# A change to a kernel

A Trainium2 kernel in Tile. Each change is traced through the code before it is run; then its result is given, and at the end why.

## The reference

~~~python
import jax, jax.numpy as jnp
from jax import lax
import numpy as np
D_MODEL = 1024
BATCH = 1
SEQ = 512
DEPTH = 1
GDN_HEADS = 8
GDN_DK = 128
GDN_DV = 128
GDN_CONV = 4
GDN_CHUNK = 64
FOX_HEADS = 8
FOX_DH = 128
FOX_BLOCK = 128
D_FF = 4 * D_MODEL
EPS = 1e-6
GDN_QK_W = GDN_HEADS * GDN_DK
GDN_V_W = GDN_HEADS * GDN_DV
FOX_W = FOX_HEADS * FOX_DH
IN_SPLITS = (GDN_QK_W, GDN_QK_W, GDN_V_W, GDN_V_W, GDN_HEADS, GDN_HEADS,
             FOX_W, FOX_W, FOX_W, FOX_HEADS, D_MODEL, D_MODEL)
N_IN = sum(IN_SPLITS)
kernel_name = "hybrid_gdn_fox_gated_merge_block"
def rmsnorm(x, g):
    xf = x.astype(jnp.float32)
    y = xf * lax.rsqrt(jnp.mean(xf * xf, axis=-1, keepdims=True) + EPS)
    return (y * g.astype(jnp.float32)).astype(x.dtype)
def l2norm(x):
    xf = x.astype(jnp.float32)
    return xf * lax.rsqrt(jnp.sum(xf * xf, axis=-1, keepdims=True) + EPS)
def to_heads(x, n_heads):
    b, t, w = x.shape
    return x.reshape(b, t, n_heads, w // n_heads).transpose(0, 2, 1, 3)
def causal_depthwise_conv(x, w):
    k_width = w.shape[0]
    t = x.shape[1]
    xp = jnp.pad(x, ((0, 0), (k_width - 1, 0), (0, 0)))
    y = xp[:, 0:t] * w[0]
    for i in range(1, k_width):
        y = y + xp[:, i:i + t] * w[i]
    return y
def gated_delta_rule_chunked(q, k, v, g, beta):
    b, h, t, dk = q.shape
    dv = v.shape[-1]
    c = GDN_CHUNK
    n = t // c
    q = q.reshape(b, h, n, c, dk)
    k = k.reshape(b, h, n, c, dk)
    v = v.reshape(b, h, n, c, dv)
    g = g.reshape(b, h, n, c)
    beta = beta.reshape(b, h, n, c)
    G = jnp.cumsum(g, axis=-1)
    diff = G[..., :, None] - G[..., None, :]
    tri_incl = jnp.tril(jnp.ones((c, c), dtype=bool))
    tri_strict = jnp.tril(jnp.ones((c, c), dtype=bool), -1)
    decay = jnp.where(tri_incl, jnp.exp(jnp.where(tri_incl, diff, 0.0)), 0.0)
    kk = jnp.einsum('bhncd,bhnsd->bhncs', k, k)
    a_mat = jnp.where(tri_strict, beta[..., None] * kk * decay, 0.0)
    eye = jnp.eye(c, dtype=jnp.float32)
    rhs = jnp.concatenate([v * beta[..., None], k * (beta * jnp.exp(G))[..., None]], axis=-1)
    a_full = jnp.broadcast_to(a_mat + eye, (b, h, n, c, c))
    sol = lax.linalg.triangular_solve(a_full, rhs, left_side=True, lower=True,
                                      unit_diagonal=True)
    value, k_cum = sol[..., :dv], sol[..., dv:]
    attn_intra = jnp.einsum('bhncd,bhnsd->bhncs', q, k) * decay
    q_dec = q * jnp.exp(G)[..., None]
    g_last = G[..., -1:]
    k_dec = k * jnp.exp(g_last - G)[..., None]
    chunk_decay = jnp.exp(g_last[..., 0])
    def step(s, inp):
        value_c, kcum_c, attn_c, qdec_c, kdec_c, dec_c = inp
        v_new = value_c - jnp.einsum('bhcd,bhde->bhce', kcum_c, s)
        o = (jnp.einsum('bhcd,bhde->bhce', qdec_c, s)
             + jnp.einsum('bhcs,bhse->bhce', attn_c, v_new))
        s = s * dec_c[..., None, None] + jnp.einsum('bhcd,bhce->bhde', kdec_c, v_new)
        return s, o
    xs = tuple(jnp.moveaxis(a, 2, 0) for a in (value, k_cum, attn_intra, q_dec, k_dec, chunk_decay))
    s0 = jnp.zeros((b, h, dk, dv), jnp.float32)
    _, o = lax.scan(step, s0, xs)
    return jnp.moveaxis(o, 0, 2).reshape(b, h, t, dv)
def forgetting_attention(q, k, v, log_f):
    t = q.shape[2]
    cum = jnp.cumsum(log_f, axis=-1)
    scale = FOX_DH ** -0.5
    outs = []
    for i in range(t // FOX_BLOCK):
        q0 = i * FOX_BLOCK
        q1 = q0 + FOX_BLOCK
        s = (jnp.einsum('bhqd,bhkd->bhqk', q[:, :, q0:q1], k[:, :, :q1]) * scale
             + cum[:, :, q0:q1, None] - cum[:, :, None, :q1])
        mask = (q0 + jnp.arange(FOX_BLOCK))[:, None] >= jnp.arange(q1)[None, :]
        p = jax.nn.softmax(jnp.where(mask, s, -jnp.inf), axis=-1)
        outs.append(jnp.einsum('bhqk,bhkd->bhqd', p, v[:, :, :q1]))
    return jnp.concatenate(outs, axis=2)
def setup_inputs(seed: int = 0) -> dict:
    key = jax.random.key(seed)
    ks = jax.random.split(key, 20)
    f32 = jnp.float32
    def nrm(k, shape, fan_in):
        return jax.random.normal(k, shape, f32) * (fan_in ** -0.5)
    def gain(k, shape):
        return 1.0 + 0.02 * jax.random.normal(k, shape, f32)
    dt = jnp.exp(jax.random.uniform(ks[5], (DEPTH, GDN_HEADS), f32,
                                    minval=float(np.log(1e-3)), maxval=float(np.log(1e-1))))
    return {
        "x": jax.random.normal(ks[0], (BATCH, SEQ, D_MODEL), f32),
        "norm_mix_g": gain(ks[1], (DEPTH, D_MODEL)),
        "w_in": nrm(ks[2], (DEPTH, D_MODEL, N_IN), D_MODEL),
        "gdn_conv_w": nrm(ks[3], (DEPTH, GDN_CONV, 2 * GDN_QK_W + GDN_V_W), GDN_CONV),
        "gdn_a_log": jnp.log(jax.random.uniform(ks[4], (DEPTH, GDN_HEADS), f32, minval=1.0, maxval=16.0)),
        "gdn_dt_bias": dt + jnp.log(-jnp.expm1(-dt)),
        "gdn_norm_g": gain(ks[6], (DEPTH, GDN_DV)),
        "fox_q_norm_g": gain(ks[7], (DEPTH, FOX_DH)),
        "fox_k_norm_g": gain(ks[8], (DEPTH, FOX_DH)),
        "fox_f_bias": jax.random.uniform(ks[9], (DEPTH, FOX_HEADS), f32, minval=2.0, maxval=6.0),
        "w_proj_gdn": nrm(ks[10], (DEPTH, GDN_V_W, D_MODEL), GDN_V_W),
        "w_proj_fox": nrm(ks[11], (DEPTH, FOX_W, D_MODEL), FOX_W),
        "w_out": nrm(ks[12], (DEPTH, D_MODEL, D_MODEL), D_MODEL),
        "norm_mlp_g": gain(ks[13], (DEPTH, D_MODEL)),
        "w_up": nrm(ks[14], (DEPTH, D_MODEL, D_FF), D_MODEL),
        "w_down": nrm(ks[15], (DEPTH, D_FF, D_MODEL), D_FF),
    }
def reference(x, norm_mix_g, w_in, gdn_conv_w, gdn_a_log, gdn_dt_bias, gdn_norm_g,
              fox_q_norm_g, fox_k_norm_g, fox_f_bias, w_proj_gdn, w_proj_fox, w_out,
              norm_mlp_g, w_up, w_down):
    f32 = jnp.float32
    b, t, _ = x.shape
    split_idx = [int(i) for i in np.cumsum(IN_SPLITS)[:-1]]
    for l in range(DEPTH):
        u = rmsnorm(x, norm_mix_g[l])
        proj = u @ w_in[l]
        (gq, gk, gv, gz, ga, gb, fq, fk, fv, ff, gate_a, gate_b) = jnp.split(proj, split_idx, axis=-1)
        qkv = jax.nn.silu(causal_depthwise_conv(jnp.concatenate([gq, gk, gv], axis=-1), gdn_conv_w[l]))
        cq, ck, cv = jnp.split(qkv, [GDN_QK_W, 2 * GDN_QK_W], axis=-1)
        qh = l2norm(to_heads(cq, GDN_HEADS)) * (GDN_DK ** -0.5)
        kh = l2norm(to_heads(ck, GDN_HEADS))
        vh = to_heads(cv, GDN_HEADS).astype(f32)
        beta = jax.nn.sigmoid(gb.astype(f32)).transpose(0, 2, 1)
        g = (-jnp.exp(gdn_a_log[l].astype(f32))
             * jax.nn.softplus(ga.astype(f32) + gdn_dt_bias[l].astype(f32))).transpose(0, 2, 1)
        o_a = gated_delta_rule_chunked(qh, kh, vh, g, beta).transpose(0, 2, 1, 3)
        z = gz.reshape(b, t, GDN_HEADS, GDN_DV).astype(f32)
        o_a = rmsnorm(o_a, gdn_norm_g[l]) * jax.nn.silu(z)
        y_a = o_a.reshape(b, t, GDN_V_W).astype(x.dtype) @ w_proj_gdn[l]
        fqh = rmsnorm(to_heads(fq, FOX_HEADS), fox_q_norm_g[l]).astype(f32)
        fkh = rmsnorm(to_heads(fk, FOX_HEADS), fox_k_norm_g[l]).astype(f32)
        fvh = to_heads(fv, FOX_HEADS).astype(f32)
        log_f = jax.nn.log_sigmoid(ff.astype(f32) + fox_f_bias[l].astype(f32)).transpose(0, 2, 1)
        o_b = forgetting_attention(fqh, fkh, fvh, log_f).transpose(0, 2, 1, 3)
        y_b = o_b.reshape(b, t, FOX_W).astype(x.dtype) @ w_proj_fox[l]
        merged = jax.nn.sigmoid(gate_a) * y_a + jax.nn.sigmoid(gate_b) * y_b
        h = x + merged @ w_out[l]
        hn = rmsnorm(h, norm_mlp_g[l])
        x = h + jnp.square(jax.nn.relu(hn @ w_up[l])) @ w_down[l]
    return x
_drawn_inputs = setup_inputs
def setup_inputs(seed=0):
    import zlib
    import numpy as np
    out = dict(_drawn_inputs(seed))
    spreads = {}
    factors = {'norm_mix_g': 4.378,
     'gdn_norm_g': 8.0,
     'fox_q_norm_g': 8.0,
     'fox_k_norm_g': 8.0,
     'norm_mlp_g': 12.158}
    for name, (base, spread) in spreads.items():
        noise = np.random.default_rng([zlib.crc32(name.encode()), seed]).standard_normal(out[name].shape)
        drawn = base * np.exp(spread * noise) if base else spread * noise
        out[name] = __import__('jax').numpy.asarray(drawn.astype(out[name].dtype))
    for name, factor in factors.items():
        out[name] = (out[name] * factor).astype(out[name].dtype)
    return out
~~~

## The kernel

This version passes the check below. Parts that the changes do not touch are left out, as marked.

~~~python
from contextlib import ExitStack
import concourse.bass as bass
import concourse.tile as tile
from concourse import mybir
from concourse.masks import (make_identity, make_lower_triangular, make_upper_triangular)
F32 = mybir.dt.float32
F32R = mybir.dt.float32r
AF = mybir.ActivationFunctionType
ALU = mybir.AluOpType
AX = mybir.AxisListType
PSUM = bass.MemoryType.PSUM
DRAM = bass.MemoryType.DRAM
P = 128
T = 512
D = 1024
KT = D // P
H = 8
NCH = T // P
EPS = 1e-6
NPG = 53
NACC = 12
NB21 = 2
LA_MLP = 3
LA_RAW_MLP = 5
PER_UNIT = 2
PIN = (400, 400, 0)
NMM = 3
NZX = 5
DC = 2
IN_AT = 6
LATE = 2
NFW = 2
NWARM = 10
NZ1 = 5
LA_NEW = 7
LA_RAW = 3
LA_SPLIT = 2
INV_STEP = (2500, 900)
def hybrid_block(tc, a, out):
    nc = tc.nc
    ctx = ExitStack()
    cp = ctx.enter_context(tc.tile_pool(name="cp", bufs=1))
    pgp = ctx.enter_context(tc.tile_pool(name="pgp", bufs=NPG))
    wraw = ctx.enter_context(tc.tile_pool(name="wraw", bufs=3))
    whl = ctx.enter_context(tc.tile_pool(name="whl", bufs=4))
    smp = ctx.enter_context(tc.tile_pool(name="smp", bufs=8))
    drp = ctx.enter_context(tc.tile_pool(name="drp", bufs=1, space=DRAM))
    mix = ExitStack()
    cm = mix.enter_context(tc.tile_pool(name="cm", bufs=1))
    rwp = mix.enter_context(tc.tile_pool(name="rwp", bufs=3))
    atp = mix.enter_context(tc.tile_pool(name="atp", bufs=1))
    sbp = mix.enter_context(tc.tile_pool(name="sbp", bufs=1))
    fxp = mix.enter_context(tc.tile_pool(name="fxp", bufs=2))
    swp = mix.enter_context(tc.tile_pool(name="swp", bufs=2))
    pmm = ctx.enter_context(tc.tile_pool(name="pmm", bufs=NMM, space=PSUM))
    psx = ExitStack()
    pat = psx.enter_context(tc.tile_pool(name="pat", bufs=8 - NMM, space=PSUM))
    n_names = [0]
    def nm(s):
        n_names[0] += 1
        return f"{s}_{n_names[0]}"
    TAGS = {"junk": 2, "proj": 4}
    TAGS_OF = {"relu": "proj", "z": "proj", "sg": "proj", "sq": "junk"}
    FOX_TAGS = ("bias", "p", "pTs")
    def page(dt=F32, s="pg"):
        if s in FOX_TAGS:
            return fxp.tile([P, T], dt, tag=s, name=nm(s))
        tag = TAGS_OF.get(s, s)
        if tag in TAGS:
            return pgp.tile([P, T], dt, tag=tag, name=nm(s), bufs=TAGS[tag])
        return pgp.tile([P, T], dt, tag="pg", name=nm(s))
    KEEP = ("ones", "ident", "c_norm_mlp_g", "ss_h", "r2_h")
    def const(shape, s, dt=F32):
        return (cp if s in KEEP else cm).tile(shape, dt, tag=s, name=s)
    def small(n, s="sm"):
        return smp.tile([P, n], F32, tag="sm", name=nm(s))
    mmfree = [f"mm{i}" for i in range(NMM)]
    def mmps(s="mm", keep=False):
        tag = mmfree.pop(0)
        t = pmm.tile([P, T], F32, tag=tag, name=nm(s), bufs=1)
        if keep:
            return t, tag
        mmfree.append(tag)
        return t
    def atps(s="at"):
        return pat.tile([P, T], F32, tag="at", name=nm(s))
    def v3(ap, n):
        return ap.rearrange("p (a b) -> p a b", a=n)
    def bc(ap, n):
        return ap.unsqueeze(2).to_broadcast(list(ap.shape) + [n])
    def cs(c):
        return slice(c * P, (c + 1) * P)
    mm = nc.tensor.matmul
    vec, act, pool = nc.vector, nc.scalar, nc.gpsimd
    def transposes(src, s):
        pt = atps(s)
        for c in range(NCH):
            nc.tensor.transpose(pt[:, cs(c)], src[:, cs(c)], ident)
        return pt
    tasks = []
    def tick():
        for t in list(tasks):
            try:
                next(t)
            except StopIteration:
                tasks.remove(t)
    def finish(*which):
        while any(t in tasks for t in which):
            tick()
    def start(gen):
        tasks.append(gen)
        return gen
    stores = []
    def store_late(dst, src):
        for _ in range(LATE):
            yield
        nc.sync.dma_start(dst, src)
# ... lines 118 to 120 left out
    NST = 7
    STREAM = [("P1", 0), ("P2", 0), ("P5", 0), ("P1", 1), ("P3", 0), ("P6", 0), ("P2", 1), ("P7", 0), ("P5", 1),
# ... lines 123 to 128 left out
    NC, NSUB = 4, 2
    ORDER = ("P1", "P2", "P5", "P3", "P6", "P7", "P4")
    MLP = [("w_o", 0, p, s_) for p, s_ in (("P1", 0), ("P2", 0), ("P1", 1), ("P2", 1))]
# ... lines 132 to 140 left out
    FACTOR = {"P1": (0, None), "P2": (3, None), "P5": (1, "P1"), "P6": (2, "P5"), "P3": (2, None), "P7": (1, "P3"),
# ... lines 142 to 146 left out
    LONE = [("P7", ("w_d", NC - 1, s_)) for s_ in range(NSUB)]
    begun = {}
    fresh = []
    def begin(n):
        nme, (w, c, s_) = seq[n]
        begun[n] = fresh[s_].tile([P, D], F32, tag="raw", name=nm("draw"))
        nc.sync.dma_start(begun[n], a[w][c, 1, s_])
    def load(n):
        nme, i = seq[n]
        if nme in FACTOR:
            w, c, s_ = i
            q, old = FACTOR[nme]
            if old is None:
                if w == "w_st":
                    raw = (swp if nme == "P1" else wraw).tile([P, D], F32, tag="raw", name=nm("sraw"))
                else:
                    raw = fresh[2 if nme == "P2" else s_].tile([P, D], F32, tag="raw", name=nm("draw"))
# ... lines 164 to 177 left out
        raw = wraw.tile([P, D], F32, tag="raw", name=nm("raw"))
# ... lines 179 to 182 left out
    def prefetch_raw(n):
        for m in range(pos[0], min(len(seq), n)):
            if m not in raws:
                load(m)
    def prefetch_new(n):
        for m in range(pos[0], min(len(seq), n)):
            if fresh and m not in raws and seq[m][0] in FACTOR and FACTOR[seq[m][0]][1] is None and seq[m][1][0] != "w_st":
                load(m)
            if seq[m] in LONE and m not in begun:
                begin(m)
    def prefetch_split(n):
        while len(units) < min(len(seq), n):
            raw, cuts = raws[len(units)]
            hi = whl.tile([P, D], F32R, tag="hi", name=nm("hi"))
# ... lines 197 to 203 left out
            lo = whl.tile([P, D], F32R, tag="lo", name=nm("lo"))
# ... lines 205 to 208 left out
    def unit(nme):
        n = pos[0]
        assert seq[n][0] == nme, (seq[n], nme)
        pos[0] += 1
        prefetch_split(n + 1 + LA_SPLIT)
        prefetch_raw(n + 1 + LA_RAW)
        prefetch_new(n + 1 + LA_NEW)
        return units[n]
    def dense(nme, rhi, rlo, cols=P):
        hi, lo = unit(nme)
        ps = mmps()
        o = ps[:cols, :]
        for k in range(KT):
            w = hi[:, k * cols:(k + 1) * cols]
            mm(o, w, rhi(k), start=(k == 0), stop=False)
            mm(o, w, rlo(k), start=False, stop=False)
        tick()
        for k in range(KT):
            mm(o, lo[:, k * cols:(k + 1) * cols], rhi(k), start=False, stop=(k == KT - 1))
        return ps
    def split(src, scale=None, dst=None):
        hi, lo = dst or (page(F32R, "hi")[:, :], page(F32R, "lo")[:, :])
        if scale is None:
            act.copy(hi, src)
            vec.tensor_tensor(lo, src, hi.bitcast(F32), op=ALU.subtract)
        else:
            act.activation(hi, src, AF.Copy, scale=scale)
            vec.scalar_tensor_tensor(lo, src, scale, hi.bitcast(F32),
                                     op0=ALU.mult, op1=ALU.subtract)
        return hi, lo
    ones = const([P, P], "ones")
    vec.memset(ones, 1.0)
    warm = const([P, 1], "warm")
    act.copy(warm, ones[:, 0:1])
    expo = const([P, 16], "expo")
    vec.memset(expo, -0.5)
    ident = const([P, P], "ident")
    make_identity(nc, ident)
    pw = atps("warm")
    for _ in range(NWARM):
        mm(pw[:, 0:P], ones, ones, start=True, stop=True)
    def small_in(name, shape, eng=None):
        t = const(shape, "c_" + name)
        (eng or nc.sync).dma_start(t, a[name])
        return t
    def small_row(name, n):
        t = const([P, n], "c_" + name)
        nc.sync.dma_start(t, a[name].partition_broadcast(P))
        return t
    mix_g = small_in("norm_mix_g", [P, KT], nc.gpsimd)
    xt = [page(s="x") for _ in range(KT)]
    for k in range(KT):
        nc.sync.dma_start(xt[k], a["xT"][k])
        if k < 2:
            prefetch_raw(2 + k)
# ... lines 264 to 268 left out
    gdn_g = small_in("gdn_norm_g", [P, 1])
    fq_g = small_in("fox_q_norm_g", [P, 1])
    fk_g = small_in("fox_k_norm_g", [P, 1])
    mlp_g = small_in("norm_mlp_g", [P, KT])
    upper = const([P, P], "upper")
    make_upper_triangular(nc, upper, diag=True)
    slow_ = const([P, P], "slow_")
    make_lower_triangular(nc, slow_, diag=False)
    slow = const([P, P], "slow", F32R)
    pool.tensor_copy(slow, slow_)
    blk_id = const([P, 32], "blk_id")
    for b in range(4):
        act.copy(blk_id[b * 32:(b + 1) * 32, :], ident[b * 32:(b + 1) * 32, b * 32:(b + 1) * 32])
    fqs = const([P, 1], "fqs")
    pool.tensor_scalar(fqs, fq_g, float(P) ** -0.5, None, op0=ALU.mult)
    def rsq(dst, src):
        pool.tensor_tensor(dst, src, expo[:, 0:src.shape[-1]], op=ALU.pow)
    def sumsq(sqs):
        pss = atps("ss")
        for c in range(NCH):
            mm(pss[:, c * 64:(c + 1) * 64], sqs[:, cs(c)], ones[:, 0:64], start=True, stop=True)
        return pss
    def inv_rms(pss, rs, rb):
        for c in range(NCH):
            vec.tensor_scalar(rs[:, c:c + 1], pss[:, c * 64:c * 64 + 1], 1.0 / D, EPS, op0=ALU.mult, op1=ALU.add)
        rsq(rs, rs)
        yield
        prb = atps("rb")
        for c in range(NCH):
            mm(prb[:, cs(c)], rs[:, c:c + 1].to_broadcast([P, P]), ident, start=True, stop=True)
        act.copy(rb, prb)
    uhi, ulo = [page(F32R, "uhi") for _ in range(KT)], [page(F32R, "ulo") for _ in range(KT)]
    rs = const([P, NCH], "rs")
    rb = const([P, T], "rb")
    def xh(k):
        return xs[k][0]
    def xl(k):
        return xs[k][1]
    def uh(k):
        return uhi[k][:, :]
    def ul(k):
        return ulo[k][:, :]
# ... lines 311 to 313 left out
    for pool_, tag, n in early:
        t = pool_.tile([P, n * T], F32R, tag=tag, name=nm("xs"))
# ... lines 316 to 336 left out
    def normalise():
        for k in range(KT):
            pool.tensor_tensor(xt[k], xt[k], rb, op=ALU.mult)
            split(xt[k], mix_g[:, k:k + 1], dst=(uh(k), ul(k)))
            nc.sync.dma_start(ud[k], xt[k])
            if k % 2:
                yield
    ud = drp.tile([KT, P, T], F32, tag="ud", name="ud")
# ... lines 345 to 348 left out
    def factors_u():
        lo, hi = slice(0, 256), slice(256, 512)
        for part in range(2):
            c = {}
            for k in (2 * part, 2 * part + 1, 2 * part + 4, 2 * part + 5):
                c[k] = page(s="ux")
                nc.sync.dma_start(c[k], ud[k])
            yield
            yield
# ... lines 358 to 360 left out
            for p in ("P5", "P7", "P6", "P3"):
                yield
                x = s1 if p == "P5" else s2
                for f in range(2):
                    k = 2 * part + f
                    o = slice(f * 256, f * 256 + 256)
                    in0, in1, op = {"P7": (c[k][:, lo], c[k][:, hi], ALU.subtract),
                                    "P5": (c[k][:, hi], c[k + 4][:, hi], ALU.subtract),
                                    "P6": (s1[:, o], c[k][:, lo], ALU.subtract),
                                    "P3": (c[k + 4][:, lo], s2[:, o], ALU.add)}[p]
                    vec.tensor_tensor(x[:, o], in0, in1, op=op)
                xh_, xl_ = split(x)
                for f in range(2):
                    o = slice(f * 256, f * 256 + 256)
                    uforms[p, 2 * part + f] = xh_[:, o], xl_[:, o]
    beta = const([P, NCH, H], "beta")
    gf = const([P, NCH, 16], "gf")
    ghi = const([P, NCH, 8], "ghi", F32R)
    glo = const([P, NCH, 8], "glo")
    kds = const([P, NCH, H], "kds")
    dec = const([P, NCH, H], "dec")
    nbe = const([P, NCH, H], "nbe")
    cc = const([P, NCH, H], "cc")
    rowd = drp.tile([3, NCH, H, P], F32, tag="rowd", name="rowd")
    def rowc(t):
        return t[:, :].unsqueeze(1).to_broadcast([P, NCH, H])
    def gates(ps):
        abT = page(s="abT")
        act.copy(abT[:64, :], ps[:64, :])
        yield from inv_rms(pss, rs, rb)
        start(normalise())
        yield
        pt = atps("abt")
        for c in range(NCH):
            mm(pt[:, c * 32:(c + 1) * 32], abT[:64, cs(c)], blk_id[0:64, :], start=True, stop=True)
        ab = const([P, NCH, 32], "ab")
        vec.tensor_tensor(ab, v3(pt[:, 0:NCH * 32], NCH), bc(rs[:, :], 32), op=ALU.mult)
        act.activation(beta, ab[:, :, 8:16], AF.Exp, scale=-1.0)
        aexp = const([P, H], "aexp")
        act.activation(aexp, alog, AF.Exp)
        yy = const([P, NCH, 16], "yy")
        vec.tensor_tensor(yy[:, :, 0:8], ab[:, :, 0:8], rowc(dtb), op=ALU.add)
# ... lines 403 to 405 left out
        vec.scalar_tensor_tensor(ee, yy, -1.0, yy, op0=ALU.mult, op1=ALU.min)
        act.activation(ee, ee, AF.Exp)
        yield
        vec.tensor_scalar(beta, beta, 1.0, None, op0=ALU.add)
        vec.reciprocal(beta, beta)
        zz = const([P, NCH, 16], "zz")
        vec.tensor_scalar(zz, ee, 2.0, None, op0=ALU.add)
        vec.reciprocal(zz, zz)
        vec.tensor_tensor(zz, zz, ee, op=ALU.mult)
        vec.tensor_tensor(ee, zz, zz, op=ALU.mult)
# ... lines 416 to 418 left out
            vec.scalar_tensor_tensor(pp, pp, 1.0 / k, ee, op0=ALU.add, op1=ALU.mult)
        vec.scalar_tensor_tensor(pp, pp, 1.0, zz, op0=ALU.add, op1=ALU.mult)
        vec.tensor_scalar(yy, yy, 0.0, None, op0=ALU.max)
        vec.scalar_tensor_tensor(gf, pp, 2.0, yy, op0=ALU.mult, op1=ALU.add)
        vec.scalar_tensor_tensor(gf[:, :, 0:8], gf[:, :, 0:8], -1.0, rowc(aexp), op0=ALU.mult, op1=ALU.mult)
        vec.tensor_scalar(gf[:, :, 8:16], gf[:, :, 8:16], -1.0, None, op0=ALU.mult)
        act.copy(ghi, gf[:, :, 0:8])
        vec.tensor_tensor(glo, gf[:, :, 0:8], ghi[:, :, :].bitcast(F32), op=ALU.subtract)
        yield
        pc = atps("cum")
        mm(pc[:, 0:64], upper, gf[:, :, :].rearrange("p a b -> p (a b)"), start=True, stop=True)
        mm(pc[:, 64:128], ones, gf[:, :, :].rearrange("p a b -> p (a b)"), start=True, stop=True)
        cum = const([P, NCH, 16], "cum")
        vec.tensor_copy(cum, v3(pc[:, 0:64], NCH))
        tot = const([P, NCH, 16], "tot")
        vec.tensor_copy(tot, v3(pc[:, 64:128], NCH))
        rows = const([P, 3, NCH, H], "rows")
        act.activation(rows[:, 0], cum[:, :, 0:8], AF.Exp)
        vec.tensor_copy(rows[:, 1], beta)
        vec.tensor_copy(cc[:, 0], cum[:, 0, 8:16])
        pre = const([P, NCH, H], "pre")
        vec.tensor_copy(pre[:, 1], tot[:, 0, 8:16])
        for c in range(2, NCH):
            vec.tensor_tensor(pre[:, c], pre[:, c - 1], tot[:, c - 1, 8:16], op=ALU.add)
        vec.tensor_tensor(cc[:, 1:], cum[:, 1:, 8:16], pre[:, 1:], op=ALU.add)
        vec.tensor_scalar(rows[:, 2], cc, -1.0, None, op0=ALU.mult)
        yield
        pt = atps("rowsT")
        nc.tensor.transpose(pt[:96, 0:P], rows[:, :, :, :].rearrange("p k c h -> p (k c h)"), ident)
        rowsT = const([96, P], "rowsT")
        vec.tensor_copy(rowsT, pt[:96, 0:P])
        nc.sync.dma_start(rowd[:, :, :, :].rearrange("k c h t -> (k c h) t"), rowsT)
        vec.tensor_tensor(kds, tot[:, :, 0:8], cum[:, :, 0:8], op=ALU.subtract)
        act.activation(kds, kds, AF.Exp)
        act.activation(dec, tot[:, :, 0:8], AF.Exp)
        vec.scalar_tensor_tensor(nbe, beta, -1.0, rows[:, 0], op0=ALU.mult, op1=ALU.mult)
    def row_tile(src, v=None):
        t = rwp.tile([P, T], F32, tag="row", name=nm("row"))
        nc.sync.dma_start(v3(t[:, :], NCH) if v else t, src)
        return t
    def row_page(kind, h):
        return row_tile(rowd[kind, :, h, :].partition_broadcast(P), True)
    G = 4
    NI = G * NCH
    B = 32
    ssqa = const([P, NCH, H], "ssqa")
    oad = drp.tile([H, P, T], F32, tag="oad", name="oad")
    zd = drp.tile([H, P, T], F32, tag="zd", name="zd")
    inverted = [False, False]
    obd = drp.tile([H, P, T], F32, tag="obd", name="obd")
    def uppers(shape=(P, NCH, P)):
        return upper[:, :].unsqueeze(1).to_broadcast(list(shape))
    def decays(g, box, after=None):
        while after is not None and after in tasks:
            yield
        hs = range(g * G, g * G + G)
        brs = {}
        for p in range(0, G, DC):
            pds = {}
            for h in hs[p:p + DC]:
                pds[h] = atps("D")
                for j, gg in enumerate((ghi[:, :, :].bitcast(F32), glo)):
                    gu = page(F32R, "gu")
                    pool.tensor_tensor(v3(gu[:, :], NCH), uppers(), bc(gg[:, :, h], P), op=ALU.mult)
                    mm(pds[h], slow, gu, start=(j == 0), stop=(j == 1))
                yield
            for h in hs[p:p + DC]:
                em = page(s="em")
                act.activation(em, pds[h], AF.Exp)
                box[h] = [em]
            yield
            for h in hs[p:p + DC]:
                em = box[h][0]
                pool.tensor_tensor(v3(em[:, :], NCH), v3(em[:, :], NCH), uppers(), op=ALU.mult)
                yield
        for h in hs:
            br = row_page(1, h)
            eb = page(s="eb")
            pool.tensor_tensor(eb, box[h][0], br, op=ALU.mult)
            box[h].append(eb)
            yield
    def project(h, j):
        ps = dense("w_gdn", uh, ul)
        cw = convw[:, h * 3 + j, :]
        y = page(s="conv")
        act.activation(y, ps, AF.Copy, scale=cw[:, 3:4])
        for i in (2, 1, 0):
            s = 3 - i
            vec.scalar_tensor_tensor(y[:, s:], ps[:, :T - s], cw[:, i:i + 1], y[:, s:],
                                     op0=ALU.mult, op1=ALU.add)
        act.activation(y, y, AF.Silu)
        return y
    def squares(src, sums):
        junk = page(s="junk")
        for c in range(NCH):
            act.activation(junk[:, cs(c)], src[:, cs(c)], AF.Square, accum_out=sums[:, c:c + 1])
    def head(h, AT, q, k, v, box, res):
        pk = transposes(k, "ktm")
        sk = small(20, "ssk")
        ss, r, r2, bv, kd = [sk[:, 4 * i:4 * i + 4] for i in range(5)]
        squares(pk, ss)
        vec.tensor_scalar(ss, ss, EPS, None, op0=ALU.add)
        rsq(r, ss)
        vec.tensor_tensor(r2, r, r, op=ALU.mult)
        vec.tensor_tensor(kd, r2, kds[:, :, h], op=ALU.mult)
        vec.tensor_tensor(bv, ss, r, op=ALU.mult)
        vec.tensor_tensor(bv, bv, beta[:, :, h], op=ALU.mult)
        kn = page(s="kn")
        vec.tensor_tensor(v3(kn[:, :], NCH), v3(pk[:, :], NCH), bc(kd, P), op=ALU.mult)
        yield
        pq = transposes(q, "qtm")
# ... lines 530 to 532 left out
        vb = page(s="vb")
        vec.tensor_tensor(v3(vb[:, :], NCH), v3(pv[:, :], NCH), bc(bv, P), op=ALU.mult)
        yield
        while len(box.get(h, ())) < 2:
            yield
        em, eb = box[h]
# ... lines 539 to 555 left out
        for kind, t in enumerate((k, q, kn, vb, am)):
            start(store_late(res[kind, :, :, hi_, :].rearrange("c p e -> p c e"), v3(t[:, :], NCH)))
    HB = B // 2
    x_id = const([P, B * HB], "x_id")
    def invert(AT, rest, ahead):
# ... lines 561 to 565 left out
        E_ = sbp.tile([P, B * B], F32, tag="sub", name=nm("E"))
        vec.transpose(E_[:, :].rearrange("p (c d i) -> p c d i", c=B, d=2),
                      dg[:, :].rearrange("p (i c) -> p c i", i=NI).unsqueeze(2).to_broadcast([P, B, 2, NI]))
        X_ = page(s="X")
# ... lines 570 to 574 left out
        for j in range(B - 1):
            r, n = B - 1 - j, j // 2 + 1
            tmp = smp.tile([P, 144], F32, tag="tmp", name=nm("tmp"), bufs=2)
# ... lines 578 to 588 left out
        XT = page(s="XT")
# ... lines 590 to 592 left out
        X2 = sbp.tile([P, NI, 64], F32, tag="sub", name=nm("X2"))
# ... lines 594 to 643 left out
    vec.transpose(x_id[:, :].rearrange("p (r c) -> p c r", c=HB),
                  blk_id[:, :].unsqueeze(2).to_broadcast([P, B, NI]))
    def fetch(g, hd, kind, c):
        t = page(s="hd")
        nc.sync.dma_start(v3(t[:, :], G), hd[kind, c])
        return [t[:, cs(i)] for i in range(G)]
    outs = []
    def gdn_out(g, c, om, junk):
        hs, s = slice(g * G, (g + 1) * G), cs(c)
# ... lines 653 to 664 left out
        pt = transposes(om, "omT")
        vec.scalar_tensor_tensor(z, pt, gdn_g, z, op0=ALU.mult, op1=ALU.mult)
        for _ in range(LATE):
            yield
        nc.sync.dma_start(oad[hs, :, s].rearrange("h p e -> p h e"), v3(z[:, :], G))
    def scan(g, AT, hd, got):
        st = None
        vs, kns, ams = got
        for c in range(NCH):
# ... lines 674 to 703 left out
            for i in range(G):
                if c > 0:
                    mm(po[:, cs(i)], qs[i], st[:, cs(i)], start=True, stop=False)
                mm(po[:, cs(i)], ams[i], vn[:, cs(i)], start=(c == 0), stop=True)
            om = page(s="om")
            act.copy(om, po)
            junk = page(s="junk")
            act.activation(junk, om, AF.Square)
            if c < NCH - 1:
# ... lines 713 to 715 left out
                qs, ams = fetch(g, hd, 1, c + 1), fetch(g, hd, 4, c + 1)
            outs.append(start(gdn_out(g, c, om, junk)))
            yield
    def group_chain(g, AT, hd, heads):
        while any(t in tasks for t in heads):
            yield
        got = []
        yield from invert(AT, INV_STEP[g], lambda: got.extend(fetch(g, hd, kind, 0) for kind in (3, 2, 4)))
        inverted[g] = True
        yield from scan(g, AT, hd, got)
    def gdn_group(g, box):
        AT = atp.tile([P, NI, P], F32, tag="AT", name=nm("AT"))
        hd = drp.tile([5, NCH, P, G, P], F32, tag=f"hd{g}", name=f"hd{g}")
        hts = []
        for i in range(G):
            h = g * G + i
            ys = []
            for j in range(3):
                ys.append(project(h, j))
                tick()
            hts.append(start(head(h, AT, *ys, box, hd)))
        return start(group_chain(g, AT, hd, hts))
    fq = []
    hold = [False]
    taken = [0]
    at = [0]
    rows_of = {}
    def bias_rows(n):
        if n < len(fq) and n not in rows_of:
            rows_of[n] = row_page(2, fq[n][0])
        return rows_of.get(n)
    def fox_worker(after=None):
        while after is not None and not inverted[after]:
            yield
        while taken[0] < H:
            if taken[0] >= len(fq) or hold[0]:
                yield
                continue
            h, qk, vt = fq[taken[0]]
            nr = bias_rows(taken[0])
            taken[0] += 1
            nd = page(s="nd")
            pool.affine_select(out=v3(nd[:, :], NCH), in_=v3(nr[:, :], NCH), compare_op=ALU.is_ge, fill=-1e30, base=0,
                               pattern=[[0, NCH], [-1, P]], channel_multiplier=1)
            sq = small(16, "fss")
            for half in range(2):
                junk = page(s="junk")
                act.activation(junk, qk[half], AF.Square)
                vec.tensor_reduce(sq[:, 4 * half:4 * half + 4], v3(junk[:, :], 4), axis=AX.X, op=ALU.add)
            vec.tensor_scalar(sq[:, 0:8], sq[:, 0:8], 1.0 / P, EPS, op0=ALU.mult, op1=ALU.add)
            rsq(sq[:, 8:16], sq[:, 0:8])
            for half in range(2):
                t = v3(qk[half][:, :], 4)
                pool.tensor_tensor(t, t, bc(sq[:, 8 + 4 * half:12 + 4 * half], P), op=ALU.mult)
            yield
            yield
            bias_rows(taken[0])
            ptq = atps("fqT")
            ptk = atps("fkT")
            for tb in range(NCH):
                t = qk[tb // 2]
                i = tb % 2
                nc.tensor.transpose(ptq[:, cs(tb)], t[:, cs(2 * i)], ident)
                nc.tensor.transpose(ptk[:, cs(tb)], t[:, cs(2 * i + 1)], ident)
            qT = page(s="fq")
            kT = page(s="fk")
            act.activation(qT, ptq, AF.Copy, scale=fqs)
# ... lines 783 to 860 left out
        def to(c, i, l, b, op=None):
            for f, x in enumerate(parts[c][1](i, l)):
                n = x.shape[-1]
                ps = bank[c, b][0][:, f * n:(f + 1) * n]
                if op is None:
                    act.copy(x, ps)
                else:
                    vec.tensor_tensor(x, x, ps, op=op)
# ... lines 869 to 909 left out
        def pages(i, l):
            if (i, l) not in ps:
                ps[i, l] = page(s="fqk")
            return [ps[i, l]]
        def done(l):
            h, v = (l0, l1)[l]
            x = [ps[i, l] for i in range(2)]
            if h is None:
                for j in range(2):
                    v[j].extend(x[tb // 2][:, tb % 2 * 256 + j * P:tb % 2 * 256 + (j + 1) * P] for tb in range(NCH))
            else:
                fq.append((h, x, v))
        return True, pages, done
    def gate_chunk(part, to):
        def pages(i, l):
            while len(to) < 4 * part + 4:
                to.append(page(s="gate"))
            return [x[:, i * 256:(i + 1) * 256] for x in to[4 * part + 2 * l:4 * part + 2 * l + 2]]
        def done(l):
            pass
        return False, pages, done
    gt = start(gates(fps[0]))
# ... lines 932 to 949 left out
    box = {}
# ... lines 951 to 964 left out
    def lst(ts_, j):
        return lambda k: ts_[k][j]
    oa = []
    def outputs_in():
        while at[0] < IN_AT or ch1 in tasks or any(t in tasks for t in (*outs, *fws, *stores)):
            yield
        for n in range(KT):
            act.activation(sga[n], sga[n], AF.Sigmoid)
            oa.append(split(row_tile(oad[n])))
            if n % 2:
                yield
    def outputs_in2():
        for n in range(KT):
            act.activation(mg[n], mg[n], AF.Sigmoid)
            obs.append(split(row_tile(obd[n])))
            yield
# ... lines 981 to 983 left out
    def merge_gdn():
        if ot in tasks:
            finish(*fws, ot)
        ps = dense("w_pg", lst(oa, 0), lst(oa, 1))
        n = len(ma)
        vec.tensor_tensor(sga[n], ps, sga[n], op=ALU.mult)
        ma.append(sga[n])
        tick()
# ... lines 992 to 1000 left out
    fresh[:] = [wraw, ctx.enter_context(tc.tile_pool(name="draw", bufs=3)),
                ctx.enter_context(tc.tile_pool(name="draw2", bufs=NB21))]
    accp = ctx.enter_context(tc.tile_pool(name="accp", bufs=NACC))
    def accpage(s):
        return accp.tile([P, T], F32, tag="acc", name=nm(s))
    def quarters(s):
        return [{(i, j): page(s=s) for j in range(2) for i in range(2)} for _ in range(NSUB)]
    def of_half(pg_, f):
        return pg_[:, f * 256:(f + 1) * 256]
    class Pinned:
        def __init__(self, eng, pinned):
            self.eng, self.pinned = eng, pinned
        def __getattr__(self, op):
            f = getattr(self.eng, op)
            return (lambda *args, **kw: tc.keep_in_program_order(f(*args, **kw))) if self.pinned[0] else f
# ... lines 1016 to 1018 left out
    SUMS = (("P5", "a"), ("P5", "b"), ("P6", "a"), ("P3", "a"), ("P3", "b"), ("P6", "b"), ("P7", "a"), ("P7", "b"),
            ("P4", "a"), ("P4", "b"))
    def form_task(q, res, p, s_, steps):
# ... lines 1022 to 1039 left out
        if "b" in steps:
# ... lines 1041 to 1043 left out
            res[p, s_] = hi, lo
    def forms_later(qs, res, steps, parts=range(NSUB), front=False):
        new = [(form_task, qs[s_], res, p, s_, st) for p, st in steps for s_ in parts]
        later[:] = new + later if front else later + new
    def cost(task):
        f, *args = task
        if f is count:
            return 0
        return 0 if f is form_task and args[2] in ("P1", "P2", "P4") and args[4] == "a" else 1
    def next_task():
        f, *args = later.pop(0)
        f(*args)
# ... lines 1056 to 1061 left out
        vec.tensor_tensor(sg, ps, sg, op=ALU.mult)
# ... lines 1063 to 1066 left out
        for _ in range(2 if n >= 4 else 0):
# ... lines 1068 to 1071 left out
    pq = ctx.enter_context(tc.tile_pool(name="pq", bufs=8 - NMM, space=PSUM))
    free = [(pq, f"pq{i}") for i in range(8 - NMM)] + [(pmm, tag) for tag in mmfree]
    def bank_new(s):
        pool_, tag = free.pop(0)
        return pool_.tile([P, T], F32, tag=tag, name=nm(s), bufs=1), (pool_, tag)
    def banks_back(key):
        free.extend(back for _, back in banks_of.pop(key))
    LAST = {"U": "P4", "V": "P3", "W": "P2", "X": "P4"}
    BANKS = {"P1": ("U", True), "P2": ("W", True), "P5": ("V", True), "P6": ("U", False), "P3": ("V", False),
# ... lines 1081 to 1086 left out
    def apart(w, c):
        return w == "w_o" or (w, c) == ("w_d", NC - 1)
    def banks(w, c, p, s_):
        b, first = ("X", True) if apart(w, c) and p == "P4" else BANKS[p]
        if first and s_ == 0:
            banks_of[w, c, b] = [bank_new("mlp"), bank_new("mlp")]
        gone = s_ == NSUB - 1 and p == ("P7" if b == "U" and apart(w, c) else LAST[b])
        return [t for t, _ in banks_of[w, c, b]], first, [(banks_back, (w, c, b))] if gone else []
    def tokens_product(c, p, s_, form, ps, first):
        whi, wlo = units[pos[0] - 1]
        shi, slo = form
        for t in range(2):
            for f in range(2):
                wh, wl = whi[:, f * T:(f + 1) * T], wlo[:, f * T:(f + 1) * T]
                k = slice(f * 256 + t * P, f * 256 + (t + 1) * P)
                last = s_ == NSUB - 1 and f == 1
                ppe.matmul(ps[t], shi[:, k], wh, start=first and s_ == 0 and f == 0, stop=False, skip_group_check=True)
                ppe.matmul(ps[t], slo[:, k], wh, start=False, stop=False, skip_group_check=True)
                ppe.matmul(ps[t], shi[:, k], wl, start=False, stop=last, skip_group_check=True)
    def add_task(acc, ps, op, by=None):
        if by is None:
            pvec.tensor_tensor(acc, acc, ps, op=op)
        else:
            pvec.scalar_tensor_tensor(acc, ps, by, acc, op0=ALU.mult, op1=ALU.add)
    def count(w, c, i, l, done):
        n = left[w, c, i, l] = left.get((w, c, i, l), 0) + 1
        if n == (1 if not apart(w, c) and (i, l) == (1, 0) else 2):
            done(i, l)
    def add_product(w, c, p, ps, done):
        add, sub = ALU.add, ALU.subtract
        for i, l, op in {"P1": [(0, 0, add)], "P2": [(0, 0, add)], "P5": [(1, 1, add)], "P3": [(0, 1, add)],
                         "P6": [(0, 1, sub)], "P7": [(1, 1, sub)] + ([(1, 0, add)] if apart(w, c) else []),
                         "P4": [(1, 0, add)]}[p]:
            for t in range(2):
                tb = 2 * i + t
                by = () if w == "w_o" else (r2_h[:, 1 if op == sub else 0, tb:tb + 1],)
                yield (add_task, accs[tb][l], ps[t], op) + by
            yield count, w, c, i, l, done
# ... lines 1125 to 1128 left out
    before = []
    ready = [2, 2]
    def h_done(i, l):
        before.append((turn_h, i, l))
    def squares_h(i, l):
        for t in range(2):
            junk = page(s="junk")
            pact.activation(junk, accs[2 * i + t][l], AF.Square, accum_out=ss_h[:, 2 * i + t, l:l + 1])
    def factor_h():
        r, m = r2_h[:, 0, :], r2_h[:, 1, :]
        pvec.tensor_tensor(r, ss_h[:, :, 0], ss_h[:, :, 1], op=ALU.add)
        pvec.tensor_scalar(r, r, 1.0 / D, EPS, op0=ALU.mult, op1=ALU.add)
        pvec.reciprocal(r, r)
        pvec.tensor_scalar(m, r, -1.0, None, op0=ALU.mult)
# ... lines 1143 to 1175 left out
    def blocks_product(c, p, s_, forms, ps, first):
        whi, wlo = units[pos[0] - 1]
        for j in range(2):
            for f in range(2):
                o = of_half(ps[s_], f)
                for part, wx in ((0, whi), (1, whi), (0, wlo)):
                    for kb in (2 * j, 2 * j + 1):
                        ppe.matmul(o, wx[:, (2 * kb + f) * P:(2 * kb + f + 1) * P], of_half(forms[j][part], kb % 2),
                                   start=first and f == 0 and part == 0 and wx is whi and kb == 0,
                                   stop=wx is wlo and kb == 3, skip_group_check=True)
    def give(i, l):
        for tb in (2 * i, 2 * i + 1):
            nc.sync.dma_start(out[tb][:, l * T:(l + 1) * T], accs[tb][l])
    MADE = {"P2": (("P1", "a"), ("P1", "b")), "P6": (("P2", "a"), ("P2", "b")), "P4": SUMS}
    evicted = []
    for k, (w, c, p, s_) in enumerate(MLP):
# ... lines 1192 to 1200 left out
        for m in new:
            hi, lo = whl.tile([P, D], F32R, tag="hi", name=nm("hi")), whl.tile([P, D], F32R, tag="lo", name=nm("lo"))
# ... lines 1203 to 1214 left out
        while any(k not in res for k in needs) or later and used + cost(later[0]) <= (3 if w == "w_o" else 3 if w == "w_u" and c == 0 else PER_UNIT):
# ... lines 1216 to 1242 left out
    def units(w):
        n = w.shape[1] // P
        return c(w.reshape(KT, P, n, P).transpose(2, 1, 0, 3).reshape(n, P, D))
# ... lines 1246 to 1274 left out
    def tokens_quarters(w):
        n = w.shape[0] // D
        wq = w.reshape(n, 2, 2, 2, P, 2, T)
        return c(np.stack([wq[:, :, j, :, :, l] for j, l in quarters], 1).transpose(0, 1, 2, 4, 3, 5)
                 .reshape(n, 4, 2, P, D))
# ... lines 1280 to 1293 left out
def kernel(**inputs):
# ... lines 1295 to 1299 left out
    aps = {n: nc.dram_tensor(n, v.shape, mybir.dt.from_np(v.dtype), kind="ExternalInput").ap()
           for n, v in arrays.items()}
    out = nc.dram_tensor("out", (NCH, P, D), F32, kind="ExternalOutput").ap()
# ... lines 1303 to 1307 left out
~~~

## The check

Each version is built for the chip and then run in the instruction-level simulator with its race detector on. The run must end, and the outputs must be finite and agree with the reference within bounds. A version can fail by a data race, a semaphore race, a deadlock, NaN or inf, wrong values, a read of memory that it has not written, or a refusal by the build. The simulator fills memory that was never written with NaN and refuses most reads of bytes that still belong to an earlier tile. Tile gives a tile its slot at its first write; tiles of one tag take their slots in the order in which the code first writes them, while other ready work may be reordered; a deadlock over slots is found when the kernel is built. The race detector takes semaphore waits and drains, with what follows from them, as order. Queue order serves between TensorE's matmuls and transposes, except in the row-tile case below; on another engine it does not order a compute instruction's write after an earlier compute instruction's read, whatever the distance. It also counts as data races, when nothing orders them, two engines on one PSUM bank and 32-partition quadrant, reads included; two matmuls from different row tiles of one tiling mode into one bank and quadrant; and two Pool instructions in which different Q7 cores both read or both write the same 16 partitions, the cores being counted from each operand's start partition. A wait on an engine's compute instruction covers its earlier compute instructions. Most reads of SBUF or PSUM bytes last written under another tensor's name are refused, padding included.

## Change 1, to the kernel above

~~~diff
--- before.py
+++ after.py
@@ -26,7 +26,7 @@
 PIN = (400, 400, 0)
 NMM = 3
 NZX = 5
-DC = 2
+DECAY_AT = (7, 1)
 IN_AT = 6
 LATE = 2
 NFW = 2
@@ -47,7 +47,7 @@
     drp = ctx.enter_context(tc.tile_pool(name="drp", bufs=1, space=DRAM))
     mix = ExitStack()
     cm = mix.enter_context(tc.tile_pool(name="cm", bufs=1))
-    rwp = mix.enter_context(tc.tile_pool(name="rwp", bufs=3))
+    rwp = mix.enter_context(tc.tile_pool(name="rwp", bufs=4))
     atp = mix.enter_context(tc.tile_pool(name="atp", bufs=1))
     sbp = mix.enter_context(tc.tile_pool(name="sbp", bufs=1))
     fxp = mix.enter_context(tc.tile_pool(name="fxp", bufs=2))
@@ -272,10 +272,6 @@
     mlp_g = small_in("norm_mlp_g", [P, KT])
     upper = const([P, P], "upper")
     make_upper_triangular(nc, upper, diag=True)
-    slow_ = const([P, P], "slow_")
-    make_lower_triangular(nc, slow_, diag=False)
-    slow = const([P, P], "slow", F32R)
-    pool.tensor_copy(slow, slow_)
     blk_id = const([P, 32], "blk_id")
     for b in range(4):
         act.copy(blk_id[b * 32:(b + 1) * 32, :], ident[b * 32:(b + 1) * 32, b * 32:(b + 1) * 32])
@@ -373,15 +369,15 @@
                 for f in range(2):
                     o = slice(f * 256, f * 256 + 256)
                     uforms[p, 2 * part + f] = xh_[:, o], xl_[:, o]
+    early_rows = [False]
     beta = const([P, NCH, H], "beta")
     gf = const([P, NCH, 16], "gf")
-    ghi = const([P, NCH, 8], "ghi", F32R)
-    glo = const([P, NCH, 8], "glo")
+    ngc = const([P, NCH, H], "ngc")
     kds = const([P, NCH, H], "kds")
     dec = const([P, NCH, H], "dec")
     nbe = const([P, NCH, H], "nbe")
     cc = const([P, NCH, H], "cc")
-    rowd = drp.tile([3, NCH, H, P], F32, tag="rowd", name="rowd")
+    rowd = drp.tile([4, NCH, H, P], F32, tag="rowd", name="rowd")
     def rowc(t):
         return t[:, :].unsqueeze(1).to_broadcast([P, NCH, H])
     def gates(ps):
@@ -422,8 +418,6 @@
         vec.scalar_tensor_tensor(gf, pp, 2.0, yy, op0=ALU.mult, op1=ALU.add)
         vec.scalar_tensor_tensor(gf[:, :, 0:8], gf[:, :, 0:8], -1.0, rowc(aexp), op0=ALU.mult, op1=ALU.mult)
         vec.tensor_scalar(gf[:, :, 8:16], gf[:, :, 8:16], -1.0, None, op0=ALU.mult)
-        act.copy(ghi, gf[:, :, 0:8])
-        vec.tensor_tensor(glo, gf[:, :, 0:8], ghi[:, :, :].bitcast(F32), op=ALU.subtract)
         yield
         pc = atps("cum")
         mm(pc[:, 0:64], upper, gf[:, :, :].rearrange("p a b -> p (a b)"), start=True, stop=True)
@@ -432,32 +426,41 @@
         vec.tensor_copy(cum, v3(pc[:, 0:64], NCH))
         tot = const([P, NCH, 16], "tot")
         vec.tensor_copy(tot, v3(pc[:, 64:128], NCH))
-        rows = const([P, 3, NCH, H], "rows")
+        rows = const([P, 4, NCH, H], "rows")
+        vec.tensor_copy(rows[:, 2], cum[:, :, 0:8])
         act.activation(rows[:, 0], cum[:, :, 0:8], AF.Exp)
         vec.tensor_copy(rows[:, 1], beta)
+        pt = atps("rowsT")
+        nc.tensor.transpose(pt[:96, 0:P], rows[:, 0:3, :, :].rearrange("p k c h -> p (k c h)"), ident)
+        rowsT = const([96, P], "rowsT")
+        vec.tensor_copy(rowsT, pt[:96, 0:P])
+        nc.gpsimd.dma_start(rowd[0:3, :, :, :].rearrange("k c h t -> (k c h) t"), rowsT)
+        vec.tensor_scalar(ngc, cum[:, :, 0:8], -1.0, None, op0=ALU.mult)
+        yield
+        early_rows[0] = True
         vec.tensor_copy(cc[:, 0], cum[:, 0, 8:16])
         pre = const([P, NCH, H], "pre")
         vec.tensor_copy(pre[:, 1], tot[:, 0, 8:16])
         for c in range(2, NCH):
             vec.tensor_tensor(pre[:, c], pre[:, c - 1], tot[:, c - 1, 8:16], op=ALU.add)
         vec.tensor_tensor(cc[:, 1:], cum[:, 1:, 8:16], pre[:, 1:], op=ALU.add)
-        vec.tensor_scalar(rows[:, 2], cc, -1.0, None, op0=ALU.mult)
-        yield
-        pt = atps("rowsT")
-        nc.tensor.transpose(pt[:96, 0:P], rows[:, :, :, :].rearrange("p k c h -> p (k c h)"), ident)
-        rowsT = const([96, P], "rowsT")
-        vec.tensor_copy(rowsT, pt[:96, 0:P])
-        nc.sync.dma_start(rowd[:, :, :, :].rearrange("k c h t -> (k c h) t"), rowsT)
+        vec.tensor_scalar(rows[:, 3], cc, -1.0, None, op0=ALU.mult)
         vec.tensor_tensor(kds, tot[:, :, 0:8], cum[:, :, 0:8], op=ALU.subtract)
         act.activation(kds, kds, AF.Exp)
         act.activation(dec, tot[:, :, 0:8], AF.Exp)
         vec.scalar_tensor_tensor(nbe, beta, -1.0, rows[:, 0], op0=ALU.mult, op1=ALU.mult)
-    def row_tile(src, v=None):
+        yield
+        pt = atps("rowsT")
+        nc.tensor.transpose(pt[:32, 0:P], rows[:, 3, :, :].rearrange("p c h -> p (c h)"), ident)
+        rowsF = const([32, P], "rowsF")
+        vec.tensor_copy(rowsF, pt[:32, 0:P])
+        nc.sync.dma_start(rowd[3, :, :, :].rearrange("c h t -> (c h) t"), rowsF)
+    def row_tile(src, v=None, eng=None):
         t = rwp.tile([P, T], F32, tag="row", name=nm("row"))
-        nc.sync.dma_start(v3(t[:, :], NCH) if v else t, src)
+        (eng or nc.sync).dma_start(v3(t[:, :], NCH) if v else t, src)
         return t
-    def row_page(kind, h):
-        return row_tile(rowd[kind, :, h, :].partition_broadcast(P), True)
+    def row_page(kind, h, eng=None):
+        return row_tile(rowd[kind, :, h, :].partition_broadcast(P), True, eng)
     G = 4
     NI = G * NCH
     B = 32
@@ -466,36 +469,30 @@
     zd = drp.tile([H, P, T], F32, tag="zd", name="zd")
     inverted = [False, False]
     obd = drp.tile([H, P, T], F32, tag="obd", name="obd")
-    def uppers(shape=(P, NCH, P)):
-        return upper[:, :].unsqueeze(1).to_broadcast(list(shape))
     def decays(g, box, after=None):
-        while after is not None and after in tasks:
+        while after is not None and after in tasks and not (after is gt and early_rows[0]):
             yield
         hs = range(g * G, g * G + G)
-        brs = {}
-        for p in range(0, G, DC):
-            pds = {}
-            for h in hs[p:p + DC]:
-                pds[h] = atps("D")
-                for j, gg in enumerate((ghi[:, :, :].bitcast(F32), glo)):
-                    gu = page(F32R, "gu")
-                    pool.tensor_tensor(v3(gu[:, :], NCH), uppers(), bc(gg[:, :, h], P), op=ALU.mult)
-                    mm(pds[h], slow, gu, start=(j == 0), stop=(j == 1))
-                yield
-            for h in hs[p:p + DC]:
-                em = page(s="em")
-                act.activation(em, pds[h], AF.Exp)
-                box[h] = [em]
-            yield
-            for h in hs[p:p + DC]:
-                em = box[h][0]
-                pool.tensor_tensor(v3(em[:, :], NCH), v3(em[:, :], NCH), uppers(), op=ALU.mult)
-                yield
+        rs_ = {}
+        def rows_in(h):
+            if h < g * G + G:
+                eng = nc.gpsimd if g == 0 and h < 2 else nc.sync
+                rs_[h] = row_page(2, h, eng), row_page(1, h, eng)
+        rows_in(hs[0])
+        for _ in range(DECAY_AT[g]):
+            yield
         for h in hs:
-            br = row_page(1, h)
+            rg, br = rs_[h]
+            rows_in(h + 1)
+            em = page(s="em")
+            for c in range(NCH):
+                act.activation(em[:, cs(c)], rg[:, cs(c)], AF.Exp, bias=ngc[:, c, h:h + 1])
+            yield
+            pool.affine_select(out=v3(em[:, :], NCH), in_=v3(em[:, :], NCH), compare_op=ALU.is_ge, fill=0.0, base=0,
+                               pattern=[[0, NCH], [1, P]], channel_multiplier=-1)
             eb = page(s="eb")
-            pool.tensor_tensor(eb, box[h][0], br, op=ALU.mult)
-            box[h].append(eb)
+            pool.tensor_tensor(eb, em, br, op=ALU.mult)
+            box[h] = [em, eb]
             yield
     def project(h, j):
         ps = dense("w_gdn", uh, ul)
@@ -742,7 +739,7 @@
     rows_of = {}
     def bias_rows(n):
         if n < len(fq) and n not in rows_of:
-            rows_of[n] = row_page(2, fq[n][0])
+            rows_of[n] = row_page(3, fq[n][0])
         return rows_of.get(n)
     def fox_worker(after=None):
         while after is not None and not inverted[after]:
~~~

### Trace

1. The hunks, in order.
   - Constants: `DC` goes, `DECAY_AT = (7, 1)` comes.
   - `rwp` grows from 3 to 4 slots of 2048 bytes per partition, tag "row".
   - `slow_` and `slow` go (512 bytes each).
   - `early_rows` is added. `ghi` and `glo` go, `ngc` [128,4,8] comes, and `rowd` grows to [4,4,8,128].
   - `gates`: `rows` grows to [128,4,4,8]. Kind 2 is now the GDN cumulative sum and kind 3 the negated fox sum. There are two transposes (96 rows, then 32 rows into `rowsF`) and two stores.
   - `row_tile` and `row_page` take an engine.
   - `decays`: two matmuls per head, the `gu` pages and the "D" banks go. In their place come a second row tile per head (`rg`), four ACT Exps with a bias, and one Pool `affine_select`.
   - `bias_rows` reads kind 3.

2. Space. Removed are 512 + 512 + 128 + 128 = 1280 bytes. Added are 2048 + 128 (`ngc`) + 128 (`rows`) + 512 (`rowsF`) = 2816. Net growth is about 1.5 KiB, and the total cannot be formed because many pools' tiles are in omitted lines. The decays stage also stops taking `gu` pages and "at" banks.

3. Is `rows` read before it is written? Kinds 2, 0 and 1 are written by `vec.tensor_copy(rows[:, 2], cum[:, :, 0:8])`, the Exp into `rows[:, 0]`, and the beta copy. The transpose then takes `rows[:, 0:3]`, 3·4·8 = 96 columns, into `pt[:96, 0:P]`. Kind 3 is written later by `vec.tensor_scalar(rows[:, 3], cc, -1.0, ...)`, and the second transpose takes only its 32 columns. `pre[:, 0]` is never written, and the reads start at `pre[:, 1]`. All bytes have a writer first.

4. DRAM order. `rowd[0:3]` is stored from the gpsimd queue, and later loads come from gpsimd or sync. The Trainium skill's DMA page says that two DMAs through one engine are not ordered and that a completion wait is needed. `rowd` is a Tile tile, so the read after the write gets its semaphore provided the store is traced first. `early_rows[0] = True` follows the store and a yield, and `decays` passes an unfinished `gt` only when that flag is set. With `after` equal to `gt`, the order holds. Which `after` each group receives is in omitted lines.

5. Kind 3 is stored one yield later than the old single store. Its reader `bias_rows` needs an entry in `fq`, filled only after fox projections. `gates` moves at every tick, so a few yields pass before several dense products do. `fox_worker` is partly omitted, but `nr = bias_rows(taken[0])` is printed. `kds`, `dec` and `nbe` still follow the same single yield, so `head` sees no later trace point. No fault shows.

6. Can the four "row" slots deadlock? Group 0 traces rg0, br0, then rg1, br1 at head 0. At head 1, rg2 and br2 need two slots. The readers of rg0 (the Exps) and br0 (the `eb` product) were traced in the preceding trip. Head 3 calls `rows_in(4)`, and `if h < g * G + G` stops it.
   In group 1 a prefetched fox row can hold one slot, giving at least five requests, among them fox, rg, br, rg', br'. The last can take the slot that rg frees after its four Exps, which need neither br' nor the fox row. No cycle appears in the printed lines.

7. Operand rules. `bias=ngc[:, c, h:h+1]` is a [128,1] fp32 SBUF operand, which ScalarE takes as a per-partition pointer. `affine_select` reads and writes `em` in SBUF on Pool, so PSUM is not involved. Its output and input start at partition 0, so each Q7 core keeps its own 16 partitions. The Exp → select → product chain goes through one tracked tile, so Tile supplies the waits.

8. Is the mask right? The predicate is t − p ≥ 0, from pattern `[1, P]` and `channel_multiplier=-1`. It keeps t ≥ p, the same set as `upper` with `diag=True`. For kept entries the old exponent was the sum of g over p < k ≤ t, and the new one is cum[t] − cum[p], which is equal. For t = p both give exp(0) = 1. Kept values are right.

9. What do the discarded entries hold before the select? In the old code, `slow` and `gu` made the sum empty for t ≤ p, so Exp received 0 and returned 1, then Pool multiplied by 0. In the new code `act.activation(em[:, cs(c)], rg[:, cs(c)], AF.Exp, bias=ngc[:, c, h:h + 1])` covers the full 128×128 square. For t < p it evaluates exp(cum[t] − cum[p]). Since g is negative, the exponent is positive and equals the decay accumulated between t and p.

10. How large is it? `norm_mix_g` is scaled by 4.378 and `w_in` has standard deviation 1/32 over 1024 inputs, so `ga` has standard deviation about 4.4. `gdn_dt_bias` inverts softplus of 1e-3 to 1e-1, so it lies between about −6.9 and −2.25. At a mid value of −4.6 the mean softplus is about 0.34 per token. `gdn_a_log` gives a factor between 1 and 16. With factor 8, |g| averages about 2.7, and 127 tokens sum to about 340. fp32 exp overflows above about 88.7. A low factor with a low bias may stay near 14, but among eight heads and four chunks an overflow is practically certain. At p = 127, t = 0 the Exp writes +inf into `em`.

11. Does a later line remove it in time? `affine_select` with `fill=0.0` comes after the Exp. As a true selection it would leave finite kept values, and `eb = em * br` would then be finite. The inf has by then been written by ACT and read by Pool. Nothing clamps `rg` or the exponent first. The fox path masks before its exponential with finite −1e30, and `gates` forms softplus from exp(−|y|). Whether the select drops inf cleanly is not stated by the Trainium skill. A multiplied mask would give inf · 0 = NaN.

12. Precision of kept entries. cum reaches magnitudes of several hundred or more, where fp32 spacing is 3e-5 to 1e-4. A difference carries about that absolute error. The reference also subtracts fp32 cumulative sums, so this is not expected to decide.

13. Weighing. Order, slots, mask and operands show no fault on printed lines. The one certain irregularity is the overflow of exp below the diagonal, met at the first Exps of a strongly decaying head. The remaining doubt is whether an inf that the select discards counts. The forecast is a non-finite value arising on the way, in `em`.

Verdict before the run: it produces NaN or inf (chance of passing: 37 in 100).

### Result

The version produced NaN or inf.

~~~text
NonfiniteError: dt.float32@row_93_612_set:[[512, 128], [1, 128]]_acted has 4376 nonfinite elements, 26.708984375%
~~~

## Trying a fix

Steps 9 and 10 found it. The message points to an ACT result on a 128×128 chunk of a "row" tile, stride 512: one of the four Exps over `rg`. Its 4376 of 16384 elements, 26.709 percent, overflow below the diagonal. The repair must mask the exponent before Exp.

~~~diff
--- before.py
+++ after.py
@@ -486,9 +486,9 @@
             rows_in(h + 1)
             em = page(s="em")
+            pool.affine_select(out=v3(em[:, :], NCH), in_=v3(rg[:, :], NCH), compare_op=ALU.is_ge, fill=-1e30, base=0,
+                               pattern=[[0, NCH], [1, P]], channel_multiplier=-1)
             for c in range(NCH):
-                act.activation(em[:, cs(c)], rg[:, cs(c)], AF.Exp, bias=ngc[:, c, h:h + 1])
-            yield
-            pool.affine_select(out=v3(em[:, :], NCH), in_=v3(em[:, :], NCH), compare_op=ALU.is_ge, fill=0.0, base=0,
-                               pattern=[[0, NCH], [1, P]], channel_multiplier=-1)
+                act.activation(em[:, cs(c)], em[:, cs(c)], AF.Exp, bias=ngc[:, c, h:h + 1])
+            yield
             eb = page(s="eb")
             pool.tensor_tensor(eb, em, br, op=ALU.mult)
~~~

Discarded entries reach Exp as -1e30 plus a bias of far smaller size and give 0, as the fox mask also relies on. Kept exponents stay at or below zero apart from rounding. Instruction and tile counts are unchanged, and `rg` is now released after the select. The remaining risks are rounding in differences of large sums and slot or trace order in left-out lines that the overflow hid; both look smaller than the cured fault. Chance of passing: 85 in 100.

The patched version passed the check.

The run confirms the cure: masked exponents now enter Exp at about −1e30. The chip was not tried. The chain gains a handover, Pool to ACT and back to Pool, so a chunk's Exp can no longer start before the select. "The repair must mask the exponent before Exp" is too strong: capping it at zero would also keep Exp finite. The comparison with the fox mask rests on left-out lines, since its Exp is not printed.

## Why change 1 failed

The message shows the deciding rule of the check: an inf in an ACT result on the way is refused, even where a later `affine_select` with `fill=0.0` is to replace it. The passing kernel was protected by its matmul of `slow` and `gu`, which left a sum of zero below the diagonal, so Exp gave 1 there. On a chip the change was not run; if the select truly replaces those entries, the output might have been finite, so harm is unclear.

The trace in hindsight. The forecast was right. Steps 9 and 10 decided it, and the message settles the doubt in step 13: an inf that a later select would discard still counts. Step 11's question, whether the select drops inf cleanly, stays open.

Step 9's "for t ≤ p … then Pool multiplied by 0" fails at t = p, where `upper` holds 1 and the 1 is kept.

Step 10's "0.34 per token" leaves out what softplus adds to max(x, 0) near zero. With mean −4.6 and deviation 4.38 it is about 0.42, so the 127-token sum at factor 8 is about 425, not 340. Its "near 14" becomes about 19. The overflow conclusion stands.

Step 4's unseen `after` argument and step 5's partly omitted `fox_worker` were not the cause. The patched version passed with those lines unchanged.

To carry over. When a causal mask moves from before an exponential to after it, work out the exponent on the discarded side with the input's real scale: a finite final result does not prevent an inf on the way, which this check refuses.
